# A change to a kernel

A Trainium2 kernel in raw Bass. Each change is traced through the code before it is run; then its result is given, and at the end why.

## The inputs

From the reference program:

~~~python
D_MODEL = 1024
BATCH = 1
SEQ = 1024
DEPTH = 1
DEC_BATCH = 8
DEC_SEQ = 8
PAST_LEN = 4096
PAGE_SIZE = 128
MLA_HEADS = 8
NOPE_DIM = 64
ROPE_DIM = 32
V_DIM = 64
Q_LORA = 384
KV_LORA = 256
MLA_WIDTH = MLA_HEADS * V_DIM
MLA_SCALE = (NOPE_DIM + ROPE_DIM) ** -0.5
ROPE_THETA = 10000.0
Q_BLOCK = 128
CONV_DIM = D_MODEL // 2
CONV_WIDTH = 3
MEM_LEN = 256
X_HEADS = 4
X_HEAD_DIM = 128
X_WIDTH = X_HEADS * X_HEAD_DIM
X_SCALE = X_HEAD_DIM ** -0.5
N_BRANCH = 3
NORM_EPS = 1e-6
DEEPNORM_ALPHA = (2 * DEPTH) ** 0.25
DEEPNORM_BETA = (8 * DEPTH) ** -0.25
NEG_INF = -1e30
SPLIT_SIZES = (Q_LORA, KV_LORA, ROPE_DIM, MLA_WIDTH,
               CONV_DIM, CONV_DIM, CONV_DIM, CONV_DIM,
               X_WIDTH, X_WIDTH, N_BRANCH * D_MODEL)
IN_COLS = int(sum(SPLIT_SIZES))
SPLIT_POINTS = tuple(int(v) for v in np.cumsum(SPLIT_SIZES)[:-1])
kernel_name = "hybrid_mla_shortconv_memxattn_step"
~~~

The reference program's inputs, by name, type and shape:

~~~text
x_prompt: float32 [1, 1024, 1024]
x_sample: float32 [8, 8, 1024]
mem_prompt: float32 [1, 256, 1024]
cache_ckv: float32 [1, 320, 128, 256]
cache_kr: float32 [1, 320, 128, 32]
cache_conv: float32 [1, 8, 2, 512]
cache_mem_k: float32 [1, 8, 256, 4, 128]
cache_mem_v: float32 [1, 8, 256, 4, 128]
page_table: int32 [8, 32]
w_in: float32 [1, 1024, 7328]
q_norm_g: float32 [1, 384]
kv_norm_g: float32 [1, 256]
w_uq: float32 [1, 384, 768]
w_uk: float32 [1, 256, 8, 64]
w_uv: float32 [1, 256, 8, 64]
conv_w: float32 [1, 3, 512]
w_mk: float32 [1, 1024, 512]
w_mv: float32 [1, 1024, 512]
w_p_mla: float32 [1, 512, 1024]
w_p_conv: float32 [1, 512, 1024]
w_p_x: float32 [1, 512, 1024]
w_o: float32 [1, 1024, 1024]
ln_g: float32 [1, 1024]
ln_b: float32 [1, 1024]
~~~

## The kernel

This version passes the check below. Parts that the changes do not touch are left out, as marked.

~~~python
from contextlib import ExitStack
import numpy as np
import concourse.bass as bass
from concourse import mybir
F32 = mybir.dt.float32
F32R = mybir.dt.float32r
I32 = mybir.dt.int32
ALU = mybir.AluOpType
ACT = mybir.ActivationFunctionType
AX = mybir.AxisListType.X
P = 128
BANK = 512
# ... lines 13 to 15 left out
SEQ, DECB, DECS, MEM = 1024, 8, 8, 256
CONV_W = 3
NS = DECB * DECS
T = SEQ + NS
NPT = SEQ // P
NT = NPT + 1
PAST, PAGE = 4096, 128
NPAGES = PAST // PAGE
H, NOPE, ROPE, VD = 8, 64, 32, 64
QK = NOPE + ROPE
HALF = ROPE // 2
QL, KVL = 384, 256
QT, CT = QL // P, KVL // P
MLAW, CONVD, XH, XD = H * VD, D // 2, 4, 128
# ... lines 30 to 60 left out
def project_latents(nc, ps, a, k, at):
# ... lines 62 to 65 left out
    RAW, CUT = 4, W // 2
# ... lines 67 to 74 left out
    with ExitStack() as c:
        sem = lambda n: k["sem"]("p1_" + n)
# ... lines 77 to 86 left out
        def _(sp):
            sp.dma_start(k["ident"][:, :], a["ident"]).then_inc(consts, 16)
            def w_dma(t):
# ... lines 90 to 92 left out
                src, s = w_in[t * P:(t + 1) * P], t % RAW
                sp.dma_start(wr[:, s, 0:LAT], src[:, 0:LAT]).then_inc(w_got[s], 16)
                sp.dma_start(wr[:, s, LAT:W], src[:, C_QX:C_QX + XW]).then_inc(w_got[s], 16)
            def x_dma(i):
                if i >= 2:
                    sp.wait_ge(turned, i - 1)
                src = a["x_prompt"][0, i * P:(i + 1) * P] if i < NPT else a["x_sample"].rearrange("b s d -> (b s) d")
# ... lines 100 to 112 left out
        def _(pe):
            pe.wait_ge(consts, 16)
            def turn(i):
                r = rows(i)
                pe.wait_ge(x_in[i % 2], 16 * (i // 2 + 1))
                if i >= 2:
                    pe.wait_ge(xh_done, i - 1)
                    pe.wait_ge(xl_done, i - 1)
                for t in range(KT):
                    last = pe.transpose(ps[:, 2 * (i % 2) + t // 4, (t % 4) * P:(t % 4) * P + r],
                                        xs[0:r, i % 2, t * P:(t + 1) * P], k["ident"][0:r, 0:r])
                last.then_inc(turned, 1)
# ... lines 125 to 160 left out
        def _(act):
            def x_hi(i):
                r = rows(i)
                act.wait_ge(turned, i + 1)
                src = ps[:, 2 * (i % 2):2 * (i % 2) + 2, :].rearrange("p b (j w) -> p (b j) w", w=P)
# ... lines 166 to 200 left out
        def _(dve):
# ... lines 202 to 206 left out
            def x_lo(i):
                r = rows(i)
                dve.wait_ge(xh_done, i + 1)
                src = ps[:, 2 * (i % 2):2 * (i % 2) + 2, :].rearrange("p b (j w) -> p (b j) w", w=P)
# ... lines 211 to 231 left out
def make_qkv(nc, ps, a, k, at):
# ... lines 233 to 245 left out
    with ExitStack() as c:
        sem = lambda n: k["sem"]("p2_" + n)
# ... lines 248 to 274 left out
        def _(pe):
            def turn(i):
                r, s = rows(i), i % 2
                pe.wait_ge(normed, i + 1)
                if i >= 2:
                    pe.wait_ge(ch_done, i - 1)
                    pe.wait_ge(cl_done, i - 1)
                for t in range(QT + CT):
                    at_ = (2 * s, t * P) if t < QT else (2 * s + 1, (t - QT) * P)
                    last = pe.transpose(ps[:, at_[0], at_[1]:at_[1] + r], tok[0:r, i, t * P:(t + 1) * P],
                                        k["ident"][0:r, 0:r])
                if i == NPT:
                    pe.wait_ge(roped, 1)
                    last = pe.transpose(ps[0:ROPE, 2 * s + 1, CT * P:CT * P + r], kr[0:r, i, :], k["ident"][0:r, 0:r])
                last.then_inc(turned, 1)
# ... lines 290 to 446 left out
def prompt_attention(nc, ps, a, k, at):
# ... lines 448 to 473 left out
    with ExitStack() as c:
        sem = lambda n: k["sem"]("p3_" + n)
        got, ready = sem("got"), sem("ready")
        turned, hi_done, lo_done = sem("turned"), sem("hi_done"), sem("lo_done")
        scored, maxed, exped, recd = sem("scored"), sem("maxed"), sem("exped"), sem("recd")
# ... lines 479 to 506 left out
        def _(pe):
            def turn(item):
                kind, n, part = item
                g = place[item]
                if g >= 2:
                    pe.wait_ge(lo_done, g - 1)
                if kind == "turn":
                    for j in range(4):
                        i = (part % 2) * 4 + j
                        src = k["q"][:, i, n * QK:(n + 1) * QK] if part < 2 else k["k"][:, i, n, :]
                        last = pe.transpose(ps[0:QK, 5 + g % 2, j * P:(j + 1) * P], src, k["ident"][:, :])
                else:
                    if part == 0:
                        pe.wait_ge(exped, n + 1)
                    for j in range(min(4, units[n][1] + 1 - 4 * part)):
                        kt = 4 * part + j
                        last = pe.transpose(ps[:, 5 + g % 2, j * P:(j + 1) * P], pr[:, n % PR, kt * P:(kt + 1) * P],
                                            k["ident"][:, :])
                last.then_inc(turned, 1)
            def scores(n):
                h, i = units[n]
                s, b = h % 2, score_bank(n)
                if n % NPT == 0:
                    pe.wait_ge(lo_done, place[("turn", h, 3)] + 1)
                gap = 2 if n % 2 else 4
                if n >= gap:
                    pe.wait_ge(exped, n - gap + 1)
                q = slice(i * P, (i + 1) * P)
                for ck in range(i // 4 + 1):
                    k0, kn = ck * BANK, min(BANK, (i + 1) * P - ck * BANK)
                    diag = ck == i // 4
                    for j, (x, w) in enumerate(((qh, kh), (qh, kl), (ql, kh))):
                        last = pe.matmul(ps[:, b + ck, 0:kn], x[:, s, q], w[:, s, k0:k0 + kn],
                                         start=(j == 0), stop=(j == 2 and not diag))
                    if diag:
                        last = pe.matmul(ps[:, b + ck, kn - P:kn], id_r[:, :], caus_r[:, :], start=False, stop=True)
                last.then_inc(scored, 1)
            def values(n):
                h, i = units[n]
                if n:
                    pe.wait_ge(y_done, n)
                for ck in range(n_chunks(n)):
                    item = ("chunk", n, ck)
                    pe.wait_ge(lo_done, place[item] + 1)
                    for j in range(min(4, i + 1 - 4 * ck)):
                        kt = 4 * ck + j
                        for x in (pth, ptl):
                            last = pe.matmul(ps[:, 7, 0:P], x[:, chunk[item] % PT, j * P:(j + 1) * P], k["v"][:, kt, h, :],
                                             start=(kt == 0 and x is pth), stop=(kt == i and x is ptl))
                last.then_inc(o_done, 1)
# ... lines 557 to 576 left out
        def _(act):
            def high(item):
                act.wait_ge(turned, place[item] + 1)
                place_free(act, item)
                src, hi, _ = ends(item)
                nc.scalar.activation(hi, src, ACT.Copy).then_inc(hi_done, 1)
            def exp(n):
# ... lines 584 to 589 left out
                src = ps[:, b:b + n_chunks(n), :].rearrange("p b w -> p (b w)")
                nc.scalar.activation(pr[:, n % PR, 0:w], src[:, 0:w], ACT.Exp, bias=nmax[:, n % SR:n % SR + 1],
                                     accum_out=tot[:, n % SR:n % SR + 1]).then_inc(exped, 1)
# ... lines 593 to 610 left out
            for i in range(NPT):
                act.wait_ge(y_turned, i + 1)
                nc.scalar.activation(k["y_mla"][:, :, i * P:(i + 1) * P],
                                     ps[:, 5 + i % 2, :].rearrange("p (t w) -> p t w", w=P), ACT.Copy).then_inc(y_kept, 1)
        @block.vector
        def _(dve):
            dve.wait_ge(got, 16)
            dve.tensor_copy(caus_r[:, :], causal[:, :]).then_inc(ready, 1)
            dve.tensor_copy(id_r[:, :], k["ident"][:, :]).then_inc(ready, 1)
            def lower(item):
                dve.wait_ge(hi_done, place[item] + 1)
                place_free(dve, item)
                src, hi, lo = ends(item)
                dve.tensor_tensor(lo, src, f32(hi), ALU.subtract).then_inc(lo_done, 1)
            def row_max(n):
                w, b = (units[n][1] + 1) * P, score_bank(n)
                dve.wait_ge(scored, n + 1)
                if n >= SR:
                    dve.wait_ge(exped, n - SR + 1)
                src = ps[:, b:b + n_chunks(n), :].rearrange("p b w -> p (b w)")
                dve.tensor_reduce(nmax[:, n % SR:n % SR + 1], src[:, 0:w], AX, ALU.max, negate=True).then_inc(maxed, 1)
            def recip(n):
                dve.wait_ge(exped, n + 1)
# ... lines 634 to 656 left out
def cross_prompt(nc, ps, a, k, at):
    m = Map(nc, at)
    MT = MEM // P
# ... lines 660 to 662 left out
    kT = m("p4_kT", [P, XH, MEM])
    pr, pt = m("p4_pr", [P, 2, MEM]), m("p4_pt", [P, 2, MT, P])
# ... lines 665 to 668 left out
    with ExitStack() as c:
        sem = lambda n: k["sem"]("p4_" + n)
        mem_in, w_got, out = sem("mem_in"), sem("w_got"), k["stored"][1]
        turned, mt_done, kv_done, kv_kept = sem("turned"), sem("mt_done"), sem("kv_done"), sem("kv_kept")
        k_turned, kt_done = sem("k_turned"), sem("kt_done")
        scored, maxed, exped, recd = sem("scored"), sem("maxed"), sem("exped"), sem("recd")
        p_turned, pt_done, o_done, y_done = sem("p_turned"), sem("pt_done"), sem("o_done"), sem("y_done")
# ... lines 676 to 686 left out
        def _(pe):
# ... lines 688 to 707 left out
            pe.wait_ge(kt_done, 1)
            pe.wait_ge(kv_kept, 4)
            def values(n):
                i, h = units[n]
                pe.wait_ge(pt_done, n + 1)
                if n >= 2:
                    pe.wait_ge(y_done, n - 1)
                for j in range(MT):
                    last = pe.matmul(ps[:, 7 - 4 * (n % 2), 0:P], pt[:, n % 2, j, :],
                                     mkv[:, 1, j, h * P:(h + 1) * P], start=(j == 0), stop=(j == MT - 1))
                last.then_inc(o_done, 1)
            for n in range(NU + 2):
                if n < NU:
                    i, h = units[n]
                    if n >= 2:
                        pe.wait_ge(exped, n - 1)
                    pe.matmul(ps[:, 4 + n % 2, 0:MEM], k["qx"][:, h, i * P:(i + 1) * P], kT[:, h, :],
                              start=True, stop=True).then_inc(scored, 1)
                if 1 <= n <= NU:
                    pe.wait_ge(exped, n)
                    if n >= 3:
                        pe.wait_ge(pt_done, n - 2)
# ... lines 730 to 732 left out
                    last.then_inc(p_turned, 1)
                if n >= 2:
                    values(n - 2)
            for i in range(NPT):
# ... lines 737 to 739 left out
                for t in range(XH):
                    last = pe.transpose(ps[:, i % 2, t * P:(t + 1) * P], y[:, i, t * P:(t + 1) * P], k["ident"][:, :])
                last.then_inc(y_turned, 1)
        @block.scalar
        def _(act):
            act.wait_ge(turned, 1)
            nc.scalar.activation(memT[:, :, :].rearrange("p t w -> p (t w)"), ps[:, 0:4, :].rearrange("p b w -> p (b w)"),
                                 ACT.Copy).then_inc(mt_done, 1)
            for n in range(NU + 1):
                if n < NU:
                    act.wait_ge(maxed, n + 1)
                    if n >= 2:
                        act.wait_ge(p_turned, n - 1)
                        act.wait_ge(recd, n - 1)
                    nc.scalar.activation(pr[:, n % 2, :], ps[:, 4 + n % 2, 0:MEM], ACT.Exp,
                                         bias=nmax[:, n % 2:n % 2 + 1],
                                         accum_out=tot[:, n % 2:n % 2 + 1]).then_inc(exped, 1)
                if n:
                    act.wait_ge(p_turned, n)
# ... lines 759 to 761 left out
                    nc.scalar.activation(pt[:, q, :, :].rearrange("p j w -> p (j w)"), ps[:, 6 - 4 * q, 0:MEM],
                                         ACT.Copy).then_inc(pt_done, 1)
            for i in range(NPT):
                act.wait_ge(y_turned, i + 1)
                nc.scalar.activation(k["y_x"][:, :, i * P:(i + 1) * P],
                                     ps[:, i % 2, :].rearrange("p (t w) -> p t w", w=P), ACT.Copy).then_inc(y_kept, 1)
        @block.vector
        def _(dve):
# ... lines 770 to 774 left out
            dve.tensor_copy(kT[:, :, :].rearrange("p h w -> p (h w)"),
                            ps[:, 4:6, :].rearrange("p b w -> p (b w)")).then_inc(kt_done, 1)
            for n in range(NU + 2):
                if n < NU:
                    dve.wait_ge(scored, n + 1)
                    if n >= 2:
                        dve.wait_ge(exped, n - 1)
# ... lines 782 to 790 left out
                if 1 <= n <= NU:
                    q = (n - 1) % 2
                    dve.wait_ge(exped, n)
                    if n >= 3:
                        dve.wait_ge(y_done, n - 2)
                    dve.reciprocal(rec[:, q:q + 1], tot[:, q:q + 1]).then_inc(recd, 1)
def decode_attention(nc, ps, a, k, at):
# ... lines 798 to 808 stand in the diff
    ptn = m("p5_ptn", [NS, 2, R])
    qc, qr = m("p5_qc", [P, 2, CT, R]), m("p5_qr", [P, 2, 4, R])
    qlat, qrope = m("p5_qlat", [P, CT, H, NS]), m("p5_qrope", [P, H, NS])
    mask = m("p5_mask", [R, DECB, NS])
    gmax, nmax, mh = m("p5_gmax", [P, 2, G + 2]), m("p5_nmax", [P, 2]), m("p5_mh", [P, 2])
    tots, tot, rec = m("p5_tots", [P, 2, G + 1]), m("p5_tot", [P, 2]), m("p5_rec", [R, 2])
    tlow, tsum = m("p5_tlow", [R, 2]), m("p5_tsum", [R, 2])
    olow, osum = m("p5_olow", [R, KVL]), m("p5_osum", [R, KVL])
    oT = m("p5_oT", [P, CT, H, NS])
    pages, rows_of = m("p5_pages", [P, DECB * NPAGES], I32), m("p5_rows", [P, NG], I32)
# ... lines 819 to 822 left out
    wuk, wukT, qsT = pre("p5_wuk", [P, CT, H * NOPE]), pre("p5_wukT", [NOPE, H, KVL]), pre("p5_qsT", [NOPE, H, NS])
    post = Map(nc, at)
    wuv = post("p5_wuv", [P, CT, H * VD])
    with ExitStack() as c:
        sem = lambda n: k["sem"]("p5a_" + n)
# ... lines 828 to 832 left out
        def _(sp):
            sp.dma_start(wuk[:, :, :], a["w_uk"][0].rearrange("(t p) h n -> p t (h n)", p=P)).then_inc(got, 16)
            sp.dma_start(mask[:, :, :], a["new_mask"]).then_inc(got, 16)
            sp.dma_start(pages[:, :], a["page_table"].rearrange("(o b) n -> o (b n)", o=1)
                         .broadcast_to((P, DECB * NPAGES))).then_inc(got, 16)
# ... lines 838 to 840 left out
        def _(pe):
            for h in range(H):
                last = pe.transpose(ps[0:QK, 4, h * NS:(h + 1) * NS], k["q_s"][:, h * QK:(h + 1) * QK],
                                    k["ident"][0:NS, 0:NS])
            last.then_inc(q_turned, 1)
            pe.wait_ge(got, 64)
            for h in range(H):
                for t in range(CT):
                    last = pe.transpose(ps[0:NOPE, h // 2, (h % 2) * KVL + t * P:(h % 2) * KVL + (t + 1) * P],
                                        wuk[:, t, h * NOPE:(h + 1) * NOPE], k["ident"][:, :])
# ... lines 851 to 853 left out
            for t in range(CT):
                for h in range(H):
                    last = pe.matmul(ps[:, 5 + t, h * NS:(h + 1) * NS], wukT[:, h, t * P:(t + 1) * P], qsT[:, h, :],
# ... lines 857 to 859 left out
        def _(act):
            act.wait_ge(w_turned, 1)
            nc.scalar.activation(wukT[:, :, :].rearrange("n h c -> n (h c)"),
                                 ps[0:NOPE, 0:4, :].rearrange("n b w -> n (b w)"), ACT.Copy).then_inc(w_kept, 1)
        @block.vector
        def _(dve):
# ... lines 866 to 869 left out
            q = ps[:, 4, :].rearrange("p (h w) -> p h w", w=NS)
# ... lines 871 to 875 left out
            for j in range(4):
                part = slice(32 * j, 32 * (j + 1))
# ... lines 878 to 881 left out
    with ExitStack() as c:
        sem = lambda n: k["sem"]("p5_" + n)
        raw_in = [sem(f"raw_in{j}") for j in range(NAT)]
        raw_r_in = [sem(f"raw_r_in{j}") for j in range(RAWR)]
        turned, kt_done = sem("turned"), sem("kt_done")
        r_turned, rt_done = sem("r_turned"), sem("rt_done")
        q_ready = sem("q_ready")
        scored, s_done = sem("scored"), sem("s_done")
        upper, shifted, low_max, maxed, exped = (sem("upper"), sem("shifted"), sem("low_max"), sem("maxed"),
# ... lines 891 to 898 stand in the diff
        def _(sp):
            page_of = [sp.alloc_register(f"page{j}") for j in range(4)]
            for n in range(NG):
                s = n % NAT
                if n >= NAT:
                    sp.wait_ge(pv_done, n - NAT + 1)
# ... lines 905 to 911 left out
        def _(pe):
            def turn(n):
                s = n % NAT
                pe.wait_ge(raw_in[s], 64 * (n // NAT + 1))
                for t in range(CT):
                    u = CT * n + t
                    if u >= 3:
                        pe.wait_ge(kt_done, u - 2)
                    for j in range(4):
# ... lines 921 to 930 stand in the diff
                bank = 4 + it % 2
                pe.wait_ge(q_ready, b + 1)
                if it >= 2:
                    pe.wait_ge(s_done, it - 1)
                for t in range(CT):
# ... lines 936 to 948 stand in the diff
                    pe.wait_ge(s_done, it - 1)
                    o = ps[0:R, 4 + it % 2, 0:NS]
# ... lines 951 to 971 stand in the diff
                    pe.matmul(ps[0:R, 7, 0:KVL], ptn[:, b % 2, :], k["cn"][:, :], start=True, stop=False)
                for f in range(2):
                    for e in range(2):
                        last = pe.matmul(ps[e * R:(e + 1) * R, 7, 0:KVL], pt[:, n % 2, f, e * R:(e + 1) * R],
# ... lines 976 to 1009 stand in the diff
                    act.wait_ge(tot_done, b - 1)
                r = R if g < 0 else P
                x = sn[:, b % 2, :] if g < 0 else sc[:, (b * G + g) % NAT, :]
# ... lines 1013 to 1028 stand in the diff
                    nc.scalar.activation(olow[:, :], ps[R:2 * R, 7, 0:KVL], ACT.Copy).then_inc(olow_done, 1)
        @block.vector
        def _(dve):
            def queries(b):
                s = b % 2
                if b >= 2:
                    dve.wait_ge(scored, item(b - 2, G) + 1)
                tok = slice(b * DECS, (b + 1) * DECS)
                for t in range(CT):
                    dve.tensor_copy(qc[:, s, t, :].rearrange("p (h w) -> p h w", w=DECS), qlat[:, t, :, tok])
                for j in range(4):
# ... lines 1040 to 1056 stand in the diff
                                         ALU.add, ALU.max, gmax[:, b % 2, g:g + 1]).then_inc(s_done, 1)
                if g == G - 1:
                    it += 1
                    s = b % 2
                    dve.wait_ge(s_done, it)
                    if b >= 2:
                        dve.wait_ge(shifted, b - 1)
# ... lines 1064 to 1070 stand in the diff
                    if b >= 2:
                        dve.wait_ge(low_max, b - 1)
                    dve.tensor_copy(gmax[0:R, s, G + 1:G + 2], mh[R:P, s:s + 1]).then_inc(shifted, 1)
                    dve.wait_ge(shifted, b + 1)
                    dve.wait_ge(s_done, it + 1)
                    if b >= 2:
                        dve.wait_ge(exped, (b - 1) * (G + 1))
# ... lines 1078 to 1091 stand in the diff
                if b >= 2:
                    dve.wait_ge(tot_shift, b - 1)
                    dve.wait_ge(o_normed, b - 1)
                dve.tensor_reduce(tot[:, s:s + 1], tots[:, s, :], AX, ALU.add).then_inc(tot_done, 1)
                dve.wait_ge(tot_done, b + 1)
                dve.tensor_copy(tlow[:, s:s + 1], tot[R:P, s:s + 1]).then_inc(tot_shift, 1)
                dve.wait_ge(tot_shift, b + 1)
                dve.tensor_tensor(tsum[:, s:s + 1], tot[0:R, s:s + 1], tlow[:, s:s + 1], ALU.add).then_inc(tot_sum, 1)
                dve.wait_ge(tot_sum, b + 1)
                dve.reciprocal(rec[:, s:s + 1], tsum[:, s:s + 1]).then_inc(recd, 1)
# ... lines 1102 to 1143 stand in the diff
    with ExitStack() as c:
        sem = lambda n: k["sem"]("p5c_" + n)
        got, y_done, kept = sem("got"), sem("y_done"), sem("kept")
        block = c.enter_context(nc.Block())
        @block.sync
        def _(sp):
            sp.dma_start(wuv[:, :, :], a["w_uv"][0].rearrange("(t p) h n -> p t (h n)", p=P)).then_inc(got, 16)
        @block.tensor
        def _(pe):
            pe.wait_ge(got, 16)
            for h in range(H):
                for t in range(CT):
                    last = pe.matmul(ps[0:VD, 0, h * NS:(h + 1) * NS], wuv[:, t, h * VD:(h + 1) * VD], oT[:, t, h, :],
                                     start=(t == 0), stop=(t == CT - 1))
            last.then_inc(y_done, 1)
        @block.vector
        def _(dve):
            dve.wait_ge(y_done, 1)
            src = ps[0:VD, 0, :].rearrange("p (j e w) -> p j e w", e=2, w=NS)
            for e in range(2):
                dve.tensor_copy(k["y_mla"][e * VD:(e + 1) * VD, :, SEQ:T], src[:, :, e, :])
def cross_decode(nc, ps, a, k, at):
    m = Map(nc, at)
    MT = MEM // P
    R = XH * DECS
    kv = m("p6_kv", [P, DECB, 2, MT, XW])
    kT = m("p6_kT", [P, 2, XH, MEM])
    q = m("p6_q", [P, DECB, XH, R])
    pr, pt = m("p6_pr", [R, 2, MEM]), m("p6_pt", [P, 2, MT, R])
    nmax, tot, rec = m("p6_nmax", [R, 2]), m("p6_tot", [R, 2]), m("p6_rec", [R, 2])
    o = m("p6_o", [R, 2, XW])
    with ExitStack() as c:
        sem = lambda n: k["sem"]("p6_" + n)
        k_in, v_in = [sem(f"k_in{b}") for b in range(DECB)], [sem(f"v_in{b}") for b in range(DECB)]
        cleared, q_done = sem("cleared"), sem("q_done")
        k_turned, kt_done, scored, maxed, exped, recd = (sem("k_turned"), sem("kt_done"), sem("scored"), sem("maxed"),
                                                         sem("exped"), sem("recd"))
        p_turned, pt_done, o_done, o_kept, o_turned, y_kept = (sem("p_turned"), sem("pt_done"), sem("o_done"),
                                                               sem("o_kept"), sem("o_turned"), sem("y_kept"))
        block = c.enter_context(nc.Block())
        def in_step(stages):
            for b, stage in stages:
                if 0 <= b < DECB:
                    stage(b)
        @block.sync
        def _(sp):
            for b in range(DECB):
                for j, (name, got) in enumerate((("cache_mem_k", k_in), ("cache_mem_v", v_in))):
# ... lines 1192 to 1194 left out
        def _(pe):
            def turn(b):
                pe.wait_ge(k_in[b], 16)
                if b >= 2:
                    pe.wait_ge(kt_done, b - 1)
                for h in range(XH):
                    for j in range(MT):
                        last = pe.transpose(ps[:, 2 * (b % 2) + h // 2, (h % 2) * MEM + j * P:(h % 2) * MEM + (j + 1) * P],
                                            kv[:, b, 0, j, h * P:(h + 1) * P], k["ident"][:, :])
                last.then_inc(k_turned, 1)
            def scores(b):
                pe.wait_ge(kt_done, b + 1)
                if b == 0:
                    pe.wait_ge(q_done, XH)
                if b:
                    pe.wait_ge(exped, b)
                for h in range(XH):
                    last = pe.matmul(ps[0:R, 4, 0:MEM], q[:, b, h, :], kT[:, b % 2, h, :], start=(h == 0),
                                     stop=(h == XH - 1))
                last.then_inc(scored, 1)
            def turn_probs(b):
                pe.wait_ge(exped, b + 1)
                if b:
                    pe.wait_ge(pt_done, b)
                for j in range(MT):
                    last = pe.transpose(ps[:, 5, j * R:(j + 1) * R], pr[:, b % 2, j * P:(j + 1) * P],
                                        k["ident"][0:R, 0:R])
                last.then_inc(p_turned, 1)
            def values(b):
                pe.wait_ge(pt_done, b + 1)
                pe.wait_ge(v_in[b], 16)
                if b:
                    pe.wait_ge(o_kept, b)
                for j in range(MT):
                    last = pe.matmul(ps[0:R, 6, :], pt[:, b % 2, j, :], kv[:, b, 1, j, :], start=(j == 0),
                                     stop=(j == MT - 1))
                last.then_inc(o_done, 1)
            def turn_out(b):
                pe.wait_ge(o_kept, b + 1)
                if b:
                    pe.wait_ge(y_kept, b)
                for h in range(XH):
                    last = pe.transpose(ps[:, 7, h * R:(h + 1) * R], o[:, b % 2, h * P:(h + 1) * P], k["ident"][0:R, 0:R])
                last.then_inc(o_turned, 1)
# ... lines 1239 to 1241 left out
        def _(act):
            def exps(b):
                act.wait_ge(maxed, b + 1)
                if b >= 2:
                    act.wait_ge(p_turned, b - 1)
                    act.wait_ge(recd, b - 1)
                nc.scalar.activation(pr[:, b % 2, :], ps[0:R, 4, 0:MEM], ACT.Exp, bias=nmax[:, b % 2:b % 2 + 1],
                                     accum_out=tot[:, b % 2:b % 2 + 1]).then_inc(exped, 1)
            def keep_probs(b):
                act.wait_ge(p_turned, b + 1)
                if b >= 2:
                    act.wait_ge(o_done, b - 1)
                nc.scalar.activation(pt[:, b % 2, :, :].rearrange("p j w -> p (j w)"), ps[:, 5, 0:MT * R],
                                     ACT.Copy).then_inc(pt_done, 1)
# ... lines 1256 to 1258 left out
        def _(dve):
            dve.memset(q[:, :, :, :], 0.0).then_inc(cleared, 1)
            dve.wait_ge(cleared, 1)
            for h in range(XH):
                dve.tensor_copy(q[:, :, h, h * DECS:(h + 1) * DECS],
                                k["qx_s"][:, h, :].rearrange("p (b s) -> p b s", s=DECS)).then_inc(q_done, 1)
            def keys(b):
                dve.wait_ge(k_turned, b + 1)
                if b >= 2:
                    dve.wait_ge(scored, b - 1)
                dve.tensor_copy(kT[:, b % 2, :, :].rearrange("p h w -> p (h w)"),
                                ps[:, 2 * (b % 2):2 * (b % 2) + 2, :].rearrange("p b w -> p (b w)")).then_inc(kt_done, 1)
            def maxima(b):
                dve.wait_ge(scored, b + 1)
                if b >= 2:
                    dve.wait_ge(exped, b - 1)
                dve.tensor_reduce(nmax[:, b % 2:b % 2 + 1], ps[0:R, 4, 0:MEM], AX, ALU.max, negate=True
                                  ).then_inc(maxed, 1)
            def inverse(b):
                dve.wait_ge(exped, b + 1)
                if b >= 2:
                    dve.wait_ge(o_kept, b - 1)
                dve.reciprocal(rec[:, b % 2:b % 2 + 1], tot[:, b % 2:b % 2 + 1]).then_inc(recd, 1)
            def normalise(b):
                dve.wait_ge(o_done, b + 1)
                dve.wait_ge(recd, b + 1)
                if b >= 2:
                    dve.wait_ge(o_turned, b - 1)
                dve.tensor_scalar(o[:, b % 2, :], ps[0:R, 6, :], rec[:, b % 2:b % 2 + 1], None, ALU.mult
                                  ).then_inc(o_kept, 1)
            def keep_y(b):
                dve.wait_ge(o_turned, b + 1)
                src = ps[:, 7, 0:XH * R].rearrange("p (h w) -> p h w", w=R)
# ... lines 1292 to 1308 left out
def merge(nc, ps, a, k, at):
    jobs = merge_jobs()
    UK = 4
    units = [(j, u) for j, job in enumerate(jobs) for u in range(1 if job[0] == "proj" else 2)]
    first_unit = [next(v for v, (j, _) in enumerate(units) if j == n) for n in range(len(jobs))]
    RAW, HL, ST = 4, 6, 8
# ... lines 1315 to 1353 left out
    with ExitStack() as c:
        sem = lambda n: k["sem"]("p7_" + n)
# ... lines 1356 to 1377 left out
        def _(sp):
# ... lines 1379 to 1382 left out
            def x_dma(i):
                if i >= 2:
                    sp.wait_ge(turned, i - 1)
                src = a["x_prompt"][0, i * P:(i + 1) * P] if i < NPT else a["x_sample"].rearrange("b s d -> (b s) d")
                sp.dma_start(xs[0:rows(i), i % 2, :], src).then_inc(x_in[i % 2], 16)
            def w_dma(v):
# ... lines 1389 to 1392 left out
                src = (w_p[br] if kind == "proj" else w_in)[u * UK * P:(u + 1) * UK * P, col:col + P]
# ... lines 1394 to 1486 left out
        def _(act):
            for i in range(NT):
                r = rows(i)
                act.wait_ge(turned, i + 1)
                src = ps[:, 2 * (i % 2):2 * (i % 2) + 2, :].rearrange("p b (j w) -> p (b j) w", w=P)
# ... lines 1492 to 1549 left out
        def _(dve):
# ... lines 1551 to 1560 left out
            for i in range(NT):
# ... lines 1562 to 1565 left out
                src = ps[:, 2 * (i % 2):2 * (i % 2) + 2, :].rearrange("p b (j w) -> p (b j) w", w=P)
# ... lines 1567 to 1686 left out
            for i in range(NT):
# ... lines 1688 to 1694 left out
                src = ps[0:r, 2 * s:2 * s + 2, :].rearrange("p b w -> p (b w)")
# ... lines 1696 to 1713 left out
        ps = c.enter_context(nc.psum_tensor("ps", [P, 8, BANK], F32))
        keep = Map(nc, (nc.sbuf_base + 63) // 32 * 32)
        sems = []
        def sem(name):
            sems.append(nc.alloc_semaphore(name=name))
            return sems[-1]
# ... lines 1720 to 1724 left out
        k = {"ident": keep("ident", [P, P]), "sem": sem, "stored": stored}
# ... lines 1726 to 1753 left out
def tables():
    pos = np.zeros((NT, P), np.float32)
    pos[:NPT] = np.arange(SEQ, dtype=np.float32).reshape(NPT, P)
    pos[NPT, :NS] = np.tile(PAST + np.arange(DECS, dtype=np.float32), DECB)
# ... lines 1758 to 1793 left out
~~~

## The check

Each version is built for the chip and then run in the instruction-level simulator with its race detector on. The run must end, and the outputs must be finite and agree with the reference within bounds. A version can fail by a data race, a semaphore race, a deadlock, NaN or inf, wrong values, a read of memory that it has not written, or a refusal by the build. The simulator fills memory that was never written with NaN and refuses most reads of bytes that still belong to an earlier tile.

## Change 1, to the kernel above

~~~diff
--- before.py
+++ after.py
@@ -798,11 +798,13 @@
     m = Map(nc, at)
     G = NPAGES // 4
     NG = DECB * G
-    LAG, NAT, RAWR = G, G + 10, 4
+    LAG, NAT, RAWR = G + 2, G + 14, 8
+    STEPS = range(0, NG + LAG + 2, 2)
+    side_of = {n: j + 1 for j, n in enumerate(n for n in STEPS if n + 2 < NG or (n - LAG) % G == 0)}
     R = H * DECS
     HK = BANK // 2
     raw_c, raw_r = m("p5_rawc", [P, NAT, 4, KVL]), m("p5_rawr", [P, RAWR, 4 * ROPE])
-    kT, rT = m("p5_kT", [P, 4, BANK]), m("p5_rT", [P, 2, P])
+    kT, rT = m("p5_kT", [P, 8, BANK]), m("p5_rT", [P, 4, P])
     sc, zero = m("p5_sc", [P, NAT, HK]), m("p5_zero", [P, HK])
     sn = m("p5_sn", [R, 2, NS])
     pt = m("p5_pt", [P, 2, 2, P])
@@ -891,8 +893,8 @@
                                                  sem("exped"))
         tot_done, tot_shift, tot_sum, recd = sem("tot_done"), sem("tot_shift"), sem("tot_sum"), sem("recd")
         p_turned, pt_done = sem("p_turned"), sem("pt_done")
-        pv_done, olow_done, osum_done, o_kept = sem("pv_done"), sem("olow_done"), sem("osum_done"), sem("o_kept")
-        o_normed, o_turned = sem("o_normed"), sem("o_turned")
+        pv_done, olow_done, osum_done = sem("pv_done"), sem("olow_done"), sem("osum_done")
+        o_normed = sem("o_normed")
         block = c.enter_context(nc.Block())
         item = lambda b, g: b * (G + 1) + g
         @block.sync
@@ -921,10 +923,23 @@
                         last = pe.transpose(ps[:, u % 3, j * P:(j + 1) * P], raw_c[:, s, j, t * P:(t + 1) * P],
                                             k["ident"][:, :])
                     last.then_inc(turned, 1)
-                if n:
-                    pe.wait_ge(rt_done, n)
-                pe.wait_ge(raw_r_in[n % RAWR], 16 * (n // RAWR + 1))
-                pe.transpose(ps[:, 3, 0:P], raw_r[:, n % RAWR, :], k["ident"][:, :]).then_inc(r_turned, 1)
+            def turn_side(n):
+                p = n - LAG
+                if n in side_of:
+                    pe.wait_ge(rt_done, side_of[n])
+                for x in (n + 2, n + 3):
+                    if x < NG:
+                        pe.wait_ge(raw_r_in[x % RAWR], 16 * (x // RAWR + 1))
+                        last = pe.transpose(ps[:, 3, x % 2 * P:(x % 2 + 1) * P], raw_r[:, x % RAWR, :], k["ident"][:, :])
+                if 0 <= p < NG and p % G == 0:
+                    pe.wait_ge(exped, p // G * (G + 1) + 1)
+                    last = pe.transpose(ps[0:NS, 3, 2 * P:2 * P + R], sn[:, p // G % 2, :], k["ident"][0:R, 0:R])
+                if p >= G and p % G == 0:
+                    pe.wait_ge(o_normed, p // G)
+                    for t in range(CT):
+                        w = slice((5 + t) * R, (6 + t) * R)
+                        last = pe.transpose(ps[:, 3, w], osum[:, t * P:(t + 1) * P], k["ident"][0:R, 0:R])
+                last.then_inc(r_turned, 1)
             def scores(n):
                 b, g = n // G, n % G
                 it, q = item(b, g), b % 2
@@ -936,13 +951,13 @@
                     u = CT * n + t
                     pe.wait_ge(kt_done, u + 1)
                     for e in range(2):
-                        pe.matmul(ps[e * R:(e + 1) * R, bank, 0:HK], qc[:, q, t, :], kT[:, u % 4, e * HK:(e + 1) * HK],
+                        pe.matmul(ps[e * R:(e + 1) * R, bank, 0:HK], qc[:, q, t, :], kT[:, u % 8, e * HK:(e + 1) * HK],
                                   start=(t == 0), stop=False)
-                pe.wait_ge(rt_done, n + 1)
+                pe.wait_ge(rt_done, n // 2 + 1)
                 for f in range(2):
                     for e in range(2):
                         last = pe.matmul(ps[e * R:(e + 1) * R, bank, f * P:(f + 1) * P], qr[:, q, 2 * e + f, :],
-                                         rT[:, n % 2, :], start=False, stop=(f == 1))
+                                         rT[:, n % 4, :], start=False, stop=(f == 1))
                 last.then_inc(scored, 1)
                 if g == G - 1:
                     it += 1
@@ -951,21 +966,17 @@
                     for t in range(CT):
                         pe.matmul(o, qc[:, q, t, :], k["cnT"][:, t, :], start=(t == 0), stop=False)
                     pe.matmul(o, qr[0:ROPE, q, 0, :], k["krT"][:, :], start=False, stop=True).then_inc(scored, 1)
-            def turn_probs(n):
-                b, g = n // G, n % G
-                pe.wait_ge(exped, b * (G + 1) + 2 + g)
-                if n:
-                    pe.wait_ge(pt_done, n)
-                if g == 2 and b:
-                    pe.wait_ge(o_kept, b)
-                for f in range(2):
-                    last = pe.transpose(ps[:, 6, f * P:(f + 1) * P], sc[:, n % NAT, f * P:(f + 1) * P], k["ident"][:, :])
-                if g == 0:
-                    last = pe.transpose(ps[0:NS, 6, 2 * P:2 * P + R], sn[:, b % 2, :], k["ident"][0:R, 0:R])
+            def turn_probs(p):
+                pe.wait_ge(exped, p // G * (G + 1) + 3 + p % G)
+                if p:
+                    pe.wait_ge(pt_done, p // 2)
+                for w in range(4):
+                    last = pe.transpose(ps[:, 6, w * P:(w + 1) * P], sc[:, (p + w // 2) % NAT, w % 2 * P:(w % 2 + 1) * P],
+                                        k["ident"][:, :])
                 last.then_inc(p_turned, 1)
             def values(n):
                 b, g = n // G, n % G
-                pe.wait_ge(pt_done, n + 1)
+                pe.wait_ge(pt_done, n // 2 + 1)
                 if g == 0:
                     if b:
                         pe.wait_ge(osum_done, b)
@@ -976,34 +987,33 @@
                                          raw_c[:, n % NAT, 2 * e + f, :], start=(g == 0 and f == 0 and e == 1),
                                          stop=(g == G - 1 and f == 1))
                 last.then_inc(pv_done, 1)
-            def turn_out(b):
-                pe.wait_ge(o_normed, b + 1)
-                pe.wait_ge(pt_done, min((b + 1) * G + 2, NG))
-                for t in range(CT):
-                    last = pe.transpose(ps[:, 6, t * R:(t + 1) * R], osum[:, t * P:(t + 1) * P], k["ident"][0:R, 0:R])
-                last.then_inc(o_turned, 1)
             turn(0)
-            for n in range(NG + LAG + 3):
-                if n + 1 < NG:
-                    turn(n + 1)
+            turn(1)
+            turn_side(-2)
+            for n in STEPS:
                 p = n - LAG
+                for x in (n + 2, n + 3):
+                    if x < NG:
+                        turn(x)
+                if n in side_of:
+                    turn_side(n)
                 if 0 <= p < NG:
                     turn_probs(p)
-                if n < NG:
-                    scores(n)
-                if 0 <= p - 1 < NG:
-                    values(p - 1)
-                if p >= G + 1 and (p - 1) % G == 0:
-                    turn_out((p - 1) // G - 1)
+                for x in (n, n + 1):
+                    if x < NG:
+                        scores(x)
+                for x in (p, p + 1):
+                    if 0 <= x < NG:
+                        values(x)
         @block.scalar
         def _(act):
             def copies(n):
                 for t in range(CT):
                     u = CT * n + t
                     act.wait_ge(turned, u + 1)
-                    if n >= 2:
-                        act.wait_ge(scored, item((n - 2) // G, (n - 2) % G) + 1)
-                    nc.scalar.activation(kT[:, u % 4, :], ps[:, u % 3, :], ACT.Copy).then_inc(kt_done, 1)
+                    if n >= 4:
+                        act.wait_ge(scored, item((n - 4) // G, (n - 4) % G) + 1)
+                    nc.scalar.activation(kT[:, u % 8, :], ps[:, u % 3, :], ACT.Copy).then_inc(kt_done, 1)
             def exps(b, g):
                 act.wait_ge(maxed, b + 1)
                 if g == -1 and b >= 2:
@@ -1013,16 +1023,20 @@
                 nc.scalar.activation(x, x, ACT.Exp, bias=nmax[0:r, b % 2:b % 2 + 1],
                                      accum_out=tots[0:r, b % 2, g + 1:g + 2]).then_inc(exped, 1)
             copies(0)
-            for n in range(NG + LAG + 3):
+            copies(1)
+            for n in STEPS:
                 b, g = n // G, n % G
-                if G <= n < NG + G and g < 5:
-                    for e in range(2 * g, min(2 * g + 2, G + 1)):
-                        exps(b - 1, e - 1)
-                if n + 1 < NG:
-                    copies(n + 1)
-                p = n - LAG
-                if 0 <= p - 1 < NG and (p - 1) % G == G - 1:
-                    s = (p - 1) // G
+                for x in (n + 2, n + 3):
+                    if x < NG:
+                        copies(x)
+                if G <= n < NG + G:
+                    if g == 0:
+                        exps(b - 1, -1)
+                    exps(b - 1, g)
+                    exps(b - 1, g + 1)
+                p = n - LAG + 1
+                if 0 <= p < NG and p % G == G - 1:
+                    s = p // G
                     act.wait_ge(pv_done, (s + 1) * G)
                     if s:
                         act.wait_ge(osum_done, s)
@@ -1040,17 +1054,28 @@
                     part = slice(j * ROPE, (j + 1) * ROPE)
                     last = dve.tensor_copy(qr[part, s, j, :].rearrange("p (h w) -> p h w", w=DECS), qrope[part, :, tok])
                 last.then_inc(q_ready, 1)
-            def rotary(n):
-                dve.wait_ge(r_turned, n + 1)
-                if n >= 2:
-                    dve.wait_ge(scored, item((n - 2) // G, (n - 2) % G) + 1)
-                dve.tensor_copy(rT[:, n % 2, :], ps[:, 3, 0:P]).then_inc(rt_done, 1)
+            def side(n):
+                p = n - LAG
+                dve.wait_ge(r_turned, side_of.get(n, 0) + 1)
+                if n + 2 < NG:
+                    if n >= 2:
+                        dve.wait_ge(scored, item((n - 1) // G, (n - 1) % G) + 1)
+                    x = (n + 2) % 4
+                    last = dve.tensor_copy(rT[:, x:x + 2, :].rearrange("p g w -> p (g w)"), ps[:, 3, 0:2 * P])
+                if 0 <= p < NG and p % G == 0:
+                    last = dve.tensor_copy(ptn[:, p // G % 2, :], ps[0:NS, 3, 2 * P:2 * P + R])
+                if p >= G and p % G == 0:
+                    b = p // G - 1
+                    src = ps[:, 3, 5 * R:(5 + CT) * R].rearrange("p (t h w) -> p t h w", h=H, w=DECS)
+                    for t in range(CT):
+                        last = dve.tensor_copy(oT[:, t, :, b * DECS:(b + 1) * DECS], src[:, t])
+                last.then_inc(rt_done, 1)
             def keep_scores(n):
                 b, g = n // G, n % G
                 it = item(b, g)
                 dve.wait_ge(scored, it + 1)
                 if n >= NAT:
-                    dve.wait_ge(p_turned, n - NAT + 1)
+                    dve.wait_ge(p_turned, (n - NAT) // 2 + 1)
                 if g == 0 and b >= 2:
                     dve.wait_ge(maxed, b - 1)
                 dve.tensor_tensor_reduce(sc[:, n % NAT, :], ps[:, 4 + it % 2, 0:HK], zero[:, :], 1.0, -3e38,
@@ -1064,7 +1089,7 @@
                     dve.tensor_reduce(mh[R:P, s:s + 1], gmax[R:P, s, 0:G], AX, ALU.max).then_inc(upper, 1)
                     dve.wait_ge(scored, it + 1)
                     if b >= 2:
-                        dve.wait_ge(p_turned, (b - 2) * G + 1)
+                        dve.wait_ge(p_turned, (b - 2) * G // 2 + 1)
                     dve.tensor_tensor_reduce(sn[:, s, :], ps[0:R, 4 + it % 2, 0:NS], mask[:, b, :], 1.0, -3e38,
                                              ALU.add, ALU.max, gmax[0:R, s, G:G + 1]).then_inc(s_done, 1)
                     dve.wait_ge(upper, b + 1)
@@ -1078,14 +1103,11 @@
                     dve.tensor_reduce(nmax[0:R, s:s + 1], gmax[0:R, s, :], AX, ALU.max, negate=True).then_inc(low_max, 1)
                     dve.wait_ge(low_max, b + 1)
                     dve.tensor_copy(nmax[R:P, s:s + 1], nmax[0:R, s:s + 1]).then_inc(maxed, 1)
-            def probs(n):
-                dve.wait_ge(p_turned, n + 1)
-                if n >= 2:
-                    dve.wait_ge(pv_done, n - 1)
-                last = dve.tensor_copy(pt[:, n % 2, :, :].rearrange("p f w -> p (f w)"), ps[:, 6, 0:2 * P])
-                if n % G == 0:
-                    last = dve.tensor_copy(ptn[:, n // G % 2, :], ps[0:NS, 6, 2 * P:2 * P + R])
-                last.then_inc(pt_done, 1)
+            def probs(p):
+                dve.wait_ge(p_turned, p // 2 + 1)
+                if p:
+                    dve.wait_ge(pv_done, p)
+                dve.tensor_copy(pt[:, :, :, :].rearrange("p g f w -> p (g f w)"), ps[:, 6, :]).then_inc(pt_done, 1)
             def total(b):
                 s = b % 2
                 dve.wait_ge(exped, (b + 1) * (G + 1))
@@ -1102,42 +1124,35 @@
             def finish(b):
                 dve.wait_ge(olow_done, b + 1)
                 if b:
-                    dve.wait_ge(o_turned, b)
+                    dve.wait_ge(rt_done, side_of[b * G + LAG] + 1)
                 dve.tensor_tensor(osum[:, :], ps[0:R, 7, 0:KVL], olow[:, :], ALU.add).then_inc(osum_done, 1)
                 dve.wait_ge(osum_done, b + 1)
                 dve.wait_ge(recd, b + 1)
                 dve.tensor_scalar(osum[:, :], osum[:, :], rec[:, b % 2:b % 2 + 1], None, ALU.mult).then_inc(o_normed, 1)
-            def keep_out(b):
-                dve.wait_ge(o_turned, b + 1)
-                src = ps[:, 6, 0:CT * R].rearrange("p (t h w) -> p t h w", h=H, w=DECS)
-                for t in range(CT):
-                    last = dve.tensor_copy(oT[:, t, :, b * DECS:(b + 1) * DECS], src[:, t])
-                last.then_inc(o_kept, 1)
             queries(0)
-            rotary(0)
-            for n in range(NG + LAG + 3):
+            side(-2)
+            for n in STEPS:
                 b, g = n // G, n % G
-                if n + 1 < NG:
-                    rotary(n + 1)
                 p = n - LAG
+                if n in side_of:
+                    side(n)
                 if 0 <= p < NG:
                     probs(p)
-                    if p % G == 5:
+                    if p % G == 4:
                         total(p // G)
-                if n < NG:
-                    keep_scores(n)
-                    if g == 4 and b + 1 < DECB:
-                        queries(b + 1)
-                if 0 <= p - 1 < NG and (p - 1) % G == G - 1:
-                    finish((p - 1) // G)
-                if p >= G + 1 and (p - 1) % G == 0:
-                    keep_out((p - 1) // G - 1)
+                for x in (n, n + 1):
+                    if x < NG:
+                        keep_scores(x)
+                if g == 4 and b + 1 < DECB:
+                    queries(b + 1)
+                if 0 <= p < NG and p % G == G - 2:
+                    finish(p // G)
         @block.gpsimd
         def _(pool):
             kr_rows = a["cache_kr"].rearrange("o n (p a) c -> (o n p) (a c)", a=4)
             for n in range(NG):
                 if n >= RAWR:
-                    pool.wait_ge(r_turned, n - RAWR + 1)
+                    pool.wait_ge(r_turned, (n - RAWR) // 2 + 1)
                 pool.indirect_dma_start(raw_r[:, n % RAWR, :], None, kr_rows,
                                         bass.IndirectOffsetOnAxis(rows_of[:, n:n + 1], 0),
                                         bounds_check=32 * NPG - 1).then_inc(raw_r_in[n % RAWR], 16)
~~~

### Trace

1. Hunks in order.
 - Constants: LAG = 10, NAT = 22, RAWR = 8, with G = 8 and NG = 64. STEPS = 0, 2, …, 74, and `side_of` is new. kT goes to 8 slots and rT to 4.
 - Semaphores: o_kept and o_turned go; raw_in gains four and raw_r_in gains four.
 - PE: `turn_side` puts the rotary pair, the sn transpose and the output transposes in bank 3. `scores` uses kT `u % 8` and rT `n % 4`. `turn_probs` fills bank 6 with two groups. `turn_out` goes and the loop steps by 2.
 - ACT: `copies` waits four groups back; exps and olow are rescheduled.
 - DVE: `side` replaces `rotary` and `keep_out` and takes the ptn copy. p_turned and pt_done counts are halved. `finish` waits on rt_done.
 - Pool: the r_turned count is halved.

2. `side_of`: n + 2 < 64 admits 0..60, numbered 1..31. `(n - LAG) % G == 0` adds 66 and 74, numbered 32 and 33. 62 gives 52 % 8 = 4 and is out. `turn_side(-2)` makes r_turned 1, so side n makes it side_of[n] + 1. PE waits `rt_done >= side_of[n]`, meaning every earlier side was copied, so bank 3 is free. DVE waits `side_of.get(n, 0) + 1`: 1 for -2, 2 for 0, 7 for 10, 34 for 74. Both engines run the same 34 sides. `last` is bound each time: 66 has sn and outputs, 74 has outputs.

3. Bank 3 layout: rotary 0:256, sn 256:320, outputs 5R = 320 to 448. All fit 512 columns and are disjoint. No accumulation is open there, so clearing written-bits harms nothing.

4. rT. side(-2) writes slots 0, 1; side(0) slots 2, 3; side(2) slots 0, 1 after scored >= item(0,1) + 1 = 2. At n = 8 it rewrites slots 2, 3, last used by groups 6 and 7, after scored >= 8. `scores(n)` waits `n // 2 + 1`: group 2 needs rt_done 2, set by side(0); group 63 needs 32, set by side(60), numbered 31 + 1. The counts agree.

5. kT. u % 8 with two per group recurs after four groups, and `copies` waits scored of n - 4. The three-bank rotation of `turn` keeps its kt_done wait. At step n, turn(n+3) needs copies(n+2), which needs scored of n - 2, issued at PE step n - 2. No loop arises.

6. raw_r. Slot x % 8 is refilled for n = 8 after r_turned >= 1 (pair 0, 1 turned) and for n = 63 after 28 (pair 54, 55). Each slot has its own semaphore with target 16 * (x // 8 + 1), so two DMAs never share a live count.

7. exps. At n = 8 ACT runs (0,-1), (0,0), (0,1), giving exped 3; `turn_probs(0)` at n = 10 waits 3. p = 6 waits 9, and exps(0,6), (0,7) at n = 14 give 9. The last exps are at n = 70, and p = 62 at n = 72 waits 7*9 + 9 = 72. `total(0)` at n = 14 waits 9 from ACT step 14, whose copies need only turns that PE issues at the start of step 14 and older scores. Closed without a cycle.

8. Does sn lose its protection, since its transpose left `turn_probs`? DVE rewrites sn[s] after `p_turned >= (b - 2) * G // 2 + 1`. For b = 2 this is 1, from turn_probs(0) at step 10. `turn_side(10)` is issued just before it, and the Trainium skill's TensorE page states that MATMULs start and complete in program order. The count therefore covers the sn transpose. Its input waits exped >= 9b + 1, the -1 item itself.

9. ptn. `side(10)` writes ptn[0]; `values(0)` waits pt_done 1, from `probs(0)`, later on the DVE queue. The Trainium skill calls that queue strict FIFO but warns that its DRAIN is no fence for a next DVE reader. Here the reader is PE, behind a semaphore of a later DVE instruction. The ptn copy is at most two DVE instructions ahead of that increment, as the multi-copy `q_ready` increment covers its earlier copies. Overwrite at side(26): r_turned comes from PE transposes later in program order than values(0) at step 10, so the old read is finished.

10. pt and bank 6. `probs(p)` waits p_turned p//2 + 1 and pv_done >= p, so both older groups are consumed. w // 2 picks the group and w % 2 the half; columns 0:512 match pt [g, f, w]. values(7) waits pt_done 4, set by probs(6). PE rewrites bank 6 after pt_done p // 2. sc slot 0 is rewritten by group 22 after p_turned 1, which covers groups 0 and 1; group 63 waits 21, covering 40 and 41.

11. Output path. values(7) at step 16 gives pv_done 8. ACT at n = 16 has p = 7 and copies olow; DVE at n = 16 has p = 6 and runs finish(0). Before olow, ACT needs maxed 2 from DVE step 14 and copies(18, 19). PE at step 16 needs s_done only from earlier items and pt_done from probs(6), which precedes finish in DVE order. `turn_side(18)` waits o_normed 1, then `side(18)` copies oT for b = 0. `finish(1)` at n = 24 waits rt_done side_of[18] + 1 = 11, so osum is not overwritten early. values(8) at step 18 waits osum_done 1 before touching bank 7. Last: finish(7) at 72, side(74) for b = 7, then the block ends before the wuv matmuls.

12. raw_c with NAT = 22: turn(n+3) needs pv_done n - 18, and values through n - 11 were issued by step n - 2. The semaphore targets use NAT by name. DMA lines between are left out.

13. Legality: DVE reads PSUM bank 3 and bank 6 and writes SBUF; ACT reads banks 0–2. Each destination has the source's element count. osum's two 128-column halves transpose into 64-column outputs.

14. Space: raw_c grows 16 KiB, kT 8, sc 4, raw_r 2 and rT 1, so 31 KiB. The printed p5 maps total about 155 KiB. The kept tensors and `at` are left out, so the sum against about 208 KiB cannot be formed. Semaphores grow by six net; their total is not printed either.

15. Every removed wait has a replacement with matching counts at the first, middle and final trips. The riskiest new access is the sn transpose moved into bank 3, closed by PE order and `p_turned`. The remaining doubt is unprinted space. The forecast is a pass.

Verdict before the run: it passes the check (chance of passing: 82 in 100).

### Result

The version passed the check. It also gave the right result on a Trainium2 chip.

## Why change 1 passed

A near version failed with a data race:

~~~text
PsumBankConflict: PSUM bank conflict (core 0): DVE READ(ps) and the earlier PE WRITE(ps) both use PSUM bank 3, partitions 0-31, and nothing orders them: the earlier instruction is PE instruction #2778 and engine DVE is only synchronized with PE instructions through #2769.
Prior Instruction I-8654 :  PE Matmult wait:S[p5_raw_r_in1]>=16 out=[dt.float32@ps_set+1664:[[4096, 128], [1, 128]]] in=[dt.float32@ident_49_set:[[128, 128], [1, 128]], dt.float32@p5_rawr_6608_set+128:[[1024, 128], [1, 128]]] start_tensor_calc=True stop_tensor_calc=True is_transpose=True tile_size=(128, 128) tile_position=(0, 0)  update:S[p5_r_turned]++1
[cut]
~~~

From that version to this one (the hunks that bear on the fault; 6 others are left out):

~~~diff
--- before.py
+++ after.py
@@ -800,4 +800,6 @@
     NG = DECB * G
     LAG, NAT, RAWR = G + 2, G + 14, 8
+    STEPS = range(0, NG + LAG + 2, 2)
+    side_of = {n: j + 1 for j, n in enumerate(n for n in STEPS if n + 2 < NG or (n - LAG) % G == 0)}
     R = H * DECS
     HK = BANK // 2
@@ -922,8 +924,21 @@
                                             k["ident"][:, :])
                     last.then_inc(turned, 1)
-                if n >= 2:
-                    pe.wait_ge(rt_done, n - 1)
-                pe.wait_ge(raw_r_in[n % RAWR], 16 * (n // RAWR + 1))
-                pe.transpose(ps[:, 3, n % 2 * P:(n % 2 + 1) * P], raw_r[:, n % RAWR, :], k["ident"][:, :]).then_inc(r_turned, 1)
+            def turn_side(n):
+                p = n - LAG
+                if n in side_of:
+                    pe.wait_ge(rt_done, side_of[n])
+                for x in (n + 2, n + 3):
+                    if x < NG:
+                        pe.wait_ge(raw_r_in[x % RAWR], 16 * (x // RAWR + 1))
+                        last = pe.transpose(ps[:, 3, x % 2 * P:(x % 2 + 1) * P], raw_r[:, x % RAWR, :], k["ident"][:, :])
+                if 0 <= p < NG and p % G == 0:
+                    pe.wait_ge(exped, p // G * (G + 1) + 1)
+                    last = pe.transpose(ps[0:NS, 3, 2 * P:2 * P + R], sn[:, p // G % 2, :], k["ident"][0:R, 0:R])
+                if p >= G and p % G == 0:
+                    pe.wait_ge(o_normed, p // G)
+                    for t in range(CT):
+                        w = slice((5 + t) * R, (6 + t) * R)
+                        last = pe.transpose(ps[:, 3, w], osum[:, t * P:(t + 1) * P], k["ident"][0:R, 0:R])
+                last.then_inc(r_turned, 1)
             def scores(n):
                 b, g = n // G, n % G
@@ -952,18 +967,15 @@
                         pe.matmul(o, qc[:, q, t, :], k["cnT"][:, t, :], start=(t == 0), stop=False)
                     pe.matmul(o, qr[0:ROPE, q, 0, :], k["krT"][:, :], start=False, stop=True).then_inc(scored, 1)
-            def turn_probs(n):
-                b, g = n // G, n % G
-                pe.wait_ge(exped, b * (G + 1) + 2 + g)
-                if n >= 2:
-                    pe.wait_ge(pt_done, n - 1)
-                for f in range(2):
-                    w = 2 * (n % 2) + f
-                    last = pe.transpose(ps[:, 6, w * P:(w + 1) * P], sc[:, n % NAT, f * P:(f + 1) * P], k["ident"][:, :])
-                if g == 0:
-                    last = pe.transpose(ps[0:NS, 3, 2 * P:2 * P + R], sn[:, b % 2, :], k["ident"][0:R, 0:R])
+            def turn_probs(p):
+                pe.wait_ge(exped, p // G * (G + 1) + 3 + p % G)
+                if p:
+                    pe.wait_ge(pt_done, p // 2)
+                for w in range(4):
+                    last = pe.transpose(ps[:, 6, w * P:(w + 1) * P], sc[:, (p + w // 2) % NAT, w % 2 * P:(w % 2 + 1) * P],
+                                        k["ident"][:, :])
                 last.then_inc(p_turned, 1)
             def values(n):
                 b, g = n // G, n % G
-                pe.wait_ge(pt_done, n + 1)
+                pe.wait_ge(pt_done, n // 2 + 1)
                 if g == 0:
                     if b:
@@ -976,24 +988,16 @@
                                          stop=(g == G - 1 and f == 1))
                 last.then_inc(pv_done, 1)
-            def turn_out(b):
-                pe.wait_ge(o_normed, b + 1)
-                if b:
-                    pe.wait_ge(o_kept, b)
-                for t in range(CT):
-                    w = slice(5 * R + t * R, 6 * R + t * R)
-                    last = pe.transpose(ps[:, 3, w], osum[:, t * P:(t + 1) * P], k["ident"][0:R, 0:R])
-                last.then_inc(o_turned, 1)
             turn(0)
             turn(1)
-            for n in range(0, NG + LAG + 2, 2):
+            turn_side(-2)
+            for n in STEPS:
                 p = n - LAG
                 for x in (n + 2, n + 3):
                     if x < NG:
                         turn(x)
-                for x in (p, p + 1):
-                    if 0 <= x < NG:
-                        turn_probs(x)
-                if p >= G and p % G == 0:
-                    turn_out(p // G - 1)
+                if n in side_of:
+                    turn_side(n)
+                if 0 <= p < NG:
+                    turn_probs(p)
                 for x in (n, n + 1):
                     if x < NG:
@@ -1051,9 +1055,20 @@
                     last = dve.tensor_copy(qr[part, s, j, :].rearrange("p (h w) -> p h w", w=DECS), qrope[part, :, tok])
                 last.then_inc(q_ready, 1)
-            def rotary(n):
-                dve.wait_ge(r_turned, n + 1)
-                if n >= 4:
-                    dve.wait_ge(scored, item((n - 4) // G, (n - 4) % G) + 1)
-                dve.tensor_copy(rT[:, n % 4, :], ps[:, 3, n % 2 * P:(n % 2 + 1) * P]).then_inc(rt_done, 1)
+            def side(n):
+                p = n - LAG
+                dve.wait_ge(r_turned, side_of.get(n, 0) + 1)
+                if n + 2 < NG:
+                    if n >= 2:
+                        dve.wait_ge(scored, item((n - 1) // G, (n - 1) % G) + 1)
+                    x = (n + 2) % 4
+                    last = dve.tensor_copy(rT[:, x:x + 2, :].rearrange("p g w -> p (g w)"), ps[:, 3, 0:2 * P])
+                if 0 <= p < NG and p % G == 0:
+                    last = dve.tensor_copy(ptn[:, p // G % 2, :], ps[0:NS, 3, 2 * P:2 * P + R])
+                if p >= G and p % G == 0:
+                    b = p // G - 1
+                    src = ps[:, 3, 5 * R:(5 + CT) * R].rearrange("p (t h w) -> p t h w", h=H, w=DECS)
+                    for t in range(CT):
+                        last = dve.tensor_copy(oT[:, t, :, b * DECS:(b + 1) * DECS], src[:, t])
+                last.then_inc(rt_done, 1)
             def keep_scores(n):
                 b, g = n // G, n % G
@@ -1089,13 +1104,9 @@
                     dve.wait_ge(low_max, b + 1)
                     dve.tensor_copy(nmax[R:P, s:s + 1], nmax[0:R, s:s + 1]).then_inc(maxed, 1)
-            def probs(n):
-                dve.wait_ge(p_turned, n + 1)
-                if n >= 2:
-                    dve.wait_ge(pv_done, n - 1)
-                w = n % 2 * 2 * P
-                last = dve.tensor_copy(pt[:, n % 2, :, :].rearrange("p f w -> p (f w)"), ps[:, 6, w:w + 2 * P])
-                if n % G == 0:
-                    last = dve.tensor_copy(ptn[:, n // G % 2, :], ps[0:NS, 3, 2 * P:2 * P + R])
-                last.then_inc(pt_done, 1)
+            def probs(p):
+                dve.wait_ge(p_turned, p // 2 + 1)
+                if p:
+                    dve.wait_ge(pv_done, p)
+                dve.tensor_copy(pt[:, :, :, :].rearrange("p g f w -> p (g f w)"), ps[:, 6, :]).then_inc(pt_done, 1)
             def total(b):
                 s = b % 2
@@ -1114,31 +1125,20 @@
                 dve.wait_ge(olow_done, b + 1)
                 if b:
-                    dve.wait_ge(o_turned, b)
+                    dve.wait_ge(rt_done, side_of[b * G + LAG] + 1)
                 dve.tensor_tensor(osum[:, :], ps[0:R, 7, 0:KVL], olow[:, :], ALU.add).then_inc(osum_done, 1)
                 dve.wait_ge(osum_done, b + 1)
                 dve.wait_ge(recd, b + 1)
                 dve.tensor_scalar(osum[:, :], osum[:, :], rec[:, b % 2:b % 2 + 1], None, ALU.mult).then_inc(o_normed, 1)
-            def keep_out(b):
-                dve.wait_ge(o_turned, b + 1)
-                src = ps[:, 3, 5 * R:(5 + CT) * R].rearrange("p (t h w) -> p t h w", h=H, w=DECS)
-                for t in range(CT):
-                    last = dve.tensor_copy(oT[:, t, :, b * DECS:(b + 1) * DECS], src[:, t])
-                last.then_inc(o_kept, 1)
             queries(0)
-            rotary(0)
-            rotary(1)
-            for n in range(0, NG + LAG + 2, 2):
+            side(-2)
+            for n in STEPS:
                 b, g = n // G, n % G
                 p = n - LAG
-                for x in (n + 2, n + 3):
-                    if x < NG:
-                        rotary(x)
-                for x in (p, p + 1):
-                    if 0 <= x < NG:
-                        probs(x)
-                if p >= G and p % G == 0:
-                    keep_out(p // G - 1)
-                if 0 <= p < NG and p % G == 4:
-                    total(p // G)
+                if n in side_of:
+                    side(n)
+                if 0 <= p < NG:
+                    probs(p)
+                    if p % G == 4:
+                        total(p // G)
                 for x in (n, n + 1):
                     if x < NG:
~~~

Bank 3 was the easiest place to break. PE now puts the rotary pair, the sn transpose and the output transposes there, and DVE reads all three.

Two lines make the engines alternate. PE's `turn_side` begins with `pe.wait_ge(rt_done, side_of[n])` and raises `r_turned` once, on its last transpose. DVE's `side` begins with `dve.wait_ge(r_turned, side_of.get(n, 0) + 1)` and raises `rt_done` once, on its last copy.

The near version raised `r_turned` per group, and PE waited only `if n >= 2: pe.wait_ge(rt_done, n - 1)`. PE therefore transposed group 1 with no wait on DVE. The message's PE write fits that: offset 1664 is bank 3, column 128, behind `p5_raw_r_in1 >= 16`. The DVE read is cut from the message, but the counts point to `rotary(0)`: `turn(1)` issues eight transposes before its rotary one, so #2769 is the rotary transpose of group 0, which raises `r_turned` to 1, and the write is #2778. Disjoint columns do not help. The rule, in both the message and the Trainium skill's PSUM page, counts bank and quadrant.

The earlier passing kernel also alternated, through `pe.wait_ge(rt_done, n)`. The near version's bank 6 halves had the same shape (not run past the first error); one four-part transpose group and one copy replace them.

The trace in hindsight. The forecast was right. Step 2 decided it: each side on PE waits until every earlier side is copied, and DVE waits for the whole side, so bank 3 never has two users. Step 10 did the same for bank 6.

One count is short. Step 9 puts the ptn copy at most two DVE instructions ahead of the `pt_done` increment, but from `side(18)` on two oT copies stand between it and the copy in `probs`, so it is three ahead; the verdict does not change. Step 15 named the sn transpose as the riskiest access; the near run broke on the rotary pair in the same bank, which step 2 had closed.

Step 14 could not form the space and semaphore totals, and step 12 left the DMA lines unseen; the pass settles that the build accepts them and that the run ends. The chip result is given separately and was right.

To carry over. When a PSUM bank is split into column parts so that TensorE can run ahead of VectorE, check that no TensorE write to one part can overlap a VectorE read of another, because the rule goes by bank and quadrant. Count the waits on both engines from the first trip, where guards such as `n >= 2` leave them out.
